# A change to a kernel

A Trainium2 kernel in Tile for eight cores. Each change is traced through the code before it is run; then its result is given, and at the end why.

## The inputs

From the reference program:

~~~python
D_MODEL = 1024
BATCH = 1
SEQ = 2048
DEPTH = 1
HEAD_DIM = 64
A_Q_HEADS = 8
A_KV_HEADS = 2
A_GROUP = A_Q_HEADS // A_KV_HEADS
B_HEADS = 4
B_V_DIM = 2 * HEAD_DIM
A_Q = A_Q_HEADS * HEAD_DIM
A_KV = A_KV_HEADS * HEAD_DIM
B_QK = B_HEADS * 2 * HEAD_DIM
B_V = B_HEADS * B_V_DIM
MIX_WIDTH = A_Q + B_V
IN_WIDTH = A_Q + 2 * A_KV + 2 * B_QK + B_V
D_FF = 4 * D_MODEL
GRID_W = 64
ROPE_THETA = 10000.0
REL_BUCKETS = 32
REL_MAX_DIST = 128
Q_BLOCK = 128
EPS = 1e-6
kernel_name = "hymba_style_gqa_diffattn_encoder_layer"
_drawn_inputs = setup_float32
def setup_float32(seed: int = 0) -> dict:
    key = jax.random.key(0)
    ks = jax.random.split(key, 20)
    f32 = jnp.float32
    nrm = lambda k, shape, s: jax.random.normal(k, shape, f32) * s
    return {
        "x": nrm(ks[0], (BATCH, SEQ, D_MODEL), 1.0),
        "attn_norm_g": 1.0 + nrm(ks[1], (DEPTH, D_MODEL), 0.05),
        "w_in": nrm(ks[2], (DEPTH, D_MODEL, IN_WIDTH), D_MODEL ** -0.5),
        "a_q_norm_g": 1.0 + nrm(ks[3], (DEPTH, HEAD_DIM), 0.05),
        "a_k_norm_g": 1.0 + nrm(ks[4], (DEPTH, HEAD_DIM), 0.05),
        "b_q_norm_g": 1.0 + nrm(ks[5], (DEPTH, HEAD_DIM), 0.05),
        "b_k_norm_g": 1.0 + nrm(ks[6], (DEPTH, HEAD_DIM), 0.05),
        "lambda_q1": nrm(ks[7], (DEPTH, HEAD_DIM), 0.1),
        "lambda_k1": nrm(ks[8], (DEPTH, HEAD_DIM), 0.1),
        "lambda_q2": nrm(ks[9], (DEPTH, HEAD_DIM), 0.1),
        "lambda_k2": nrm(ks[10], (DEPTH, HEAD_DIM), 0.1),
        "b_subln_g": 1.0 + nrm(ks[11], (DEPTH, B_V_DIM), 0.05),
        "rel_bias": nrm(ks[12], (REL_BUCKETS, B_HEADS), 0.5),
        "w_out": nrm(ks[13], (DEPTH, MIX_WIDTH, D_MODEL), MIX_WIDTH ** -0.5),
        "mlp_norm_g": 1.0 + nrm(ks[14], (DEPTH, D_MODEL), 0.05),
        "w_up": nrm(ks[15], (DEPTH, D_MODEL, D_FF), D_MODEL ** -0.5),
        "w_down": nrm(ks[16], (DEPTH, D_FF, D_MODEL), D_FF ** -0.5),
    }
def setup_float32(seed=0):
    import zlib
    import numpy as np
    out = dict(_drawn_inputs(seed))
    spreads = {}
    factors = {'a_q_norm_g': 8.0,
     'a_k_norm_g': 8.0,
     'lambda_k1': 23.44,
     'lambda_q2': 31.866,
     'lambda_k2': 53.156,
     'lambda_q1': 8.0}
    for name, (base, spread) in spreads.items():
        noise = np.random.default_rng([zlib.crc32(name.encode()), seed]).standard_normal(out[name].shape)
        drawn = base * np.exp(spread * noise) if base else spread * noise
        out[name] = __import__('jax').numpy.asarray(drawn.astype(out[name].dtype))
    for name, factor in factors.items():
        out[name] = (out[name] * factor).astype(out[name].dtype)
    return out
def setup_inputs():
    return {k: jnp.asarray(v).astype(jnp.bfloat16) for k, v in setup_float32(0).items()}
~~~

## The kernel

This version passes the check below. Parts that the changes do not touch are left out, as marked.

~~~python
import math
from contextlib import ExitStack
import numpy as np
import ml_dtypes
import concourse.bass as bass
from concourse import mybir
F32 = mybir.dt.float32
BF = mybir.dt.bfloat16
FH = mybir.dt.float16
ACT = mybir.ActivationFunctionType
ALU = mybir.AluOpType
AX = mybir.AxisListType
EPS = 1e-6
LAMBDA_INIT = 0.8 - 0.6 * math.exp(0.0)
GROUPS = [list(range(8))]
LAG = 5
FIRST = 1
def input_shard_spec():
    return {"x": (None, ("core_a", "core_b", "hbm"), None)}
def _rope_tables():
    half = 32
    inv = (1.0 / (np.float32(10000.0) ** (np.arange(0, half, 2, dtype=np.float32) / np.float32(half)))).astype(np.float32)
    pos = np.arange(2048)
    ar = (pos // 64).astype(np.float32)[:, None] * inv[None, :]
    ac = (pos % 64).astype(np.float32)[:, None] * inv[None, :]
    cr, sr, cc, sc = np.cos(ar), np.sin(ar), np.cos(ac), np.sin(ac)
    c = np.concatenate([cr, cr, cc, cc], axis=1)
    s = np.concatenate([-sr, sr, -sc, sc], axis=1)
    return np.concatenate([c, s], axis=1).astype(np.float32)
def _bucket(rel):
    n = np.abs(rel)
    edges = np.array([12, 16, 23, 32, 46, 64, 91])
    large = 8 + (n[..., None] >= edges).sum(-1)
    return (rel > 0) * 16 + np.where(n < 8, n, np.minimum(large, 15))
def _bias_tables():
    t = np.zeros((8, 32, 1032), np.float32)
    for r in range(8):
# ... lines 38 to 47 left out
        for lo, hi, f in ((0, 512, far[r]), (512, 768, far[left]), (768, 1024, far[right])):
            t[r, f, lo:hi] -= 1.0
    return t.reshape(256, 1032).astype(ml_dtypes.bfloat16)
def _far_tables():
    t = np.zeros((8, 32, 2304), np.float32)
    for r in range(8):
        t[r, _bucket(np.arange(2304) - 256 * r - 255), np.arange(2304)] = 1.0
    return t.reshape(256, 2304).astype(ml_dtypes.bfloat16)
def _consts():
    c = np.zeros((128, 256), np.float32)
    c[:, 0:128] = np.eye(128)
    c[:, 128:256] = np.eye(128)[::-1]
    return c.astype(ml_dtypes.bfloat16)
def kernel(tc, ins, outs):
    nc = tc.nc
    out = outs[0]
    E_ = mybir.EngineType
    PE = E_.PE
# ... lines 66 to 72 left out
    wf_d = nc.dram_tensor("bias_line_all", [4, 2304], BF)
# ... lines 74 to 76 left out
    w_d = nc.dram_tensor("bias_line", [4, 1024], BF)
# ... lines 78 to 80 left out
    W = Ws.enter_context(tc.sbuf_pool(name="W", bufs=1, side="right"))
    KVs = ExitStack()
    KV = KVs.enter_context(tc.sbuf_pool(name="KV", bufs=1))
    INs = ExitStack()
    TM = INs.enter_context(tc.sbuf_pool(name="TM", bufs=1, side="right"))
    IN = INs.enter_context(tc.sbuf_pool(name="IN", bufs=1, side="right"))
    PS = es.enter_context(tc.psum_pool(name="PS", bufs=3))
    def b2(name, dt=F32):
        return PS.tile([128, 2, 512] if dt == F32 else [128, 2, 1024], dt, name=name, tag="b2")
    def po(name, dt=F32):
        return PS.tile([128, 2, 512] if dt == F32 else [128, 2, 1024], dt, name=name, tag="o", bufs=1)
    warm = P0.tile([128, 1], F32, name="warm")
    nc.vector.memset(warm[:], 1.0)
    wz = P0.tile([128, 512], BF, name="wz")
    nc.vector.memset(wz[:], 0.0)
    wps = b2("ps_warm")
    def warm_pe(n):
        for _ in range(n):
            nc.tensor.matmul(wps[:, 0, 0:96], lhsT=wz[:, 0:128], rhs=wz[:, 0:96], start=True, stop=True)
    qaug = KV.tile([128, 8, 256], FH, name="qaug")
    kaug = KV.tile([128, 2, 8, 256], FH, name="kaug")
    nc.vector.memset(qaug[64:128], 0.0)
    x_sb = P0.tile([128, 2, 1024], BF, name="x_sb")
    xv = ins["x"][0].rearrange("(t p) d -> p t d", p=128)
    w_in = ins["w_in"][0].rearrange("(c p) n -> p c n", p=128)
    cons = P0.tile([128, 256], BF, name="cons")
    w_kb, w_vb, w_qb = {}, {}, {}
    w_qb[1] = IN.tile([128, 8, 256], BF, name="w_qb1")
    gT = IN.tile([16, 128], BF, name="gT")
    w_kva = IN.tile([128, 8, 256], BF, name="w_kva")
    w_qa = IN.tile([128, 8, 512], BF, name="w_qa")
    for w, k, i in ((w_kb, "kb", 0), (w_vb, "vb", 0), (w_qb, "qb", 0), (w_kb, "kb", 1), (w_vb, "vb", 1)):
        w[i] = IN.tile([128, 8, 256], BF, name="w_%s%d" % (k, i))
    def load_half(w, i, c0):
        nc.sync.dma_start(out=w[i][:], in_=w_in[:, :, c0 + i * 256:c0 + (i + 1) * 256])
    rope = IN.tile([128, 2, 128], F32, name="rope")
    oneh = IN.tile([32, 1032], BF, name="oneh")
    gb = KV.tile([128, 2, 64], BF, name="gb")
    g2 = KV.tile([128, 2], BF, name="g2")
    lamv = KV.tile([128, 4, 64], BF, name="lamv")
    subg = KV.tile([128, 128], BF, name="subg")
    rb = KV.tile([32, 4], BF, name="rb")
    rbs = KV.tile([32, 4], BF, name="rbs")
# ... lines 124 to 130 left out
    nc.gpsimd.dma_start(out=cons[:], in_=cons_d[:, :])
    nc.scalar.preload_act_table_set("natural_log_exp_and_others")
    nc.sync.dma_start(out=gT[0:8, :], in_=ins["attn_norm_g"][0].rearrange("(c p) -> c p", p=128))
    nc.sync.dma_start(out=gT[8:16, :], in_=ins["mlp_norm_g"][0].rearrange("(c p) -> c p", p=128))
    nc.sync.dma_start(out=w_kva[:], in_=w_in[:, :, 512:768])
    nc.gpsimd.dma_start(out=gb[:, 1, :], in_=ins["a_k_norm_g"][0].partition_broadcast(128))
    nc.gpsimd.dma_start(out=gb[:, 0, :], in_=ins["a_q_norm_g"][0].partition_broadcast(128))
    nc.gpsimd.dma_start(out=rb[:], in_=ins["rel_bias"][:, :])
    frow = IN.tile([128, 256], BF, name="frow")
    nc.gpsimd.dma_start(out=frow[:, 0:64], in_=ins["b_q_norm_g"][0].partition_broadcast(128))
    nc.gpsimd.dma_start(out=frow[:, 64:128], in_=ins["b_k_norm_g"][0].partition_broadcast(128))
    nc.gpsimd.dma_start(out=frow[:, 128:256], in_=ins["rel_bias"].rearrange("b h -> (b h)").partition_broadcast(128))
    pid_s = nc.sync.partition_id()
    nc.sync.dma_start(
        out=rope[:], in_=rope_d[bass.ds(pid_s * 256, 256), :].rearrange("(t p) c -> p t c", p=128)
    )
    nc.sync.dma_start(out=w_qa[:], in_=w_in[:, :, 0:512])
    nc.sync.dma_start(out=oneh[:], in_=oneh_d[bass.ds(pid_s * 32, 32), :])
    load_half(w_kb, 0, 1280)
    load_half(w_vb, 0, 1792)
    load_half(w_qb, 0, 768)
    for i, k in enumerate(["b_q_norm_g", "b_k_norm_g"]):
        for c in range(2):
            nc.sync.dma_start(out=g2[c * 64:(c + 1) * 64, i:i + 1], in_=ins[k][0].rearrange("(p o) -> p o", o=1))
    ident, anti = cons[:, 0:128], cons[:, 128:256]
    identh = P0.tile([128, 128], FH, name="identh")
    nc.vector.tensor_copy(out=identh[:], in_=ident)
    onesc = P0.tile([128, 1], BF, name="onesc")
    nc.vector.memset(onesc[:], 1.0)
    recvA = KV.tile([128, 8, 516], FH, name="recvA")
    recvBt = KV.tile([128, 2, 8, 1028], BF, name="recvBt")
    recvB = [recvBt[:, i] for i in range(2)]
    sendA = IN.tile([128, 516], FH, name="sendA")
    sendB = [(IN, KV)[i].tile([128, 1028], BF, name="sendB%d" % i) for i in range(2)]
    vA_s = sendA[:, 256:516].bitcast(BF).rearrange("p (t k e) -> p t k e", t=2, k=2)
    vB_s = [t[:, 512:1028].rearrange("p (t h e) -> p t h e", t=2, h=2) for t in sendB]
    nc.vector.memset(vA_s[:, :, :, 64:65], 1.0)
    for t in vB_s:
        nc.vector.memset(t[:, :, :, 128:129], 1.0)
    qpair = KV.tile([128, 4, 256], FH, name="qpair")
    qbT = KV.tile([128, 4, 256], BF, name="qbT")
    mpad = KV.tile([128, 2, 66], BF, name="mpad")
    mhalf = KV.tile([128, 16], F32, name="mhalf")
    nc.gpsimd.memset(mhalf[:], -0.5)
    nc.gpsimd.memset(mpad[:], 0.0)
    nc.gpsimd.memset(kaug[64:128], 0.0)
    nc.sync.dma_start(out=kaug[64:66].rearrange("p k s t -> p (k s t)"), in_=krow_d[:, :])
    epsc = P0.tile([128, 1], F32, name="epsc")
    nc.vector.memset(epsc[:], EPS)
    def rsqrt_act(ms, n, pool, tag):
        a = pool.tile([128, n], F32, name="rsa", tag=tag)
        nc.scalar.activation(out=a[:], in_=ms, func=ACT.Ln, bias=epsc[:])
        nc.scalar.activation(out=a[:], in_=a[:], func=ACT.Exp, scale=-0.5)
        return a
    gcol = P0.tile([128, 16], F32, name="gcol")
    xT = IN.tile([128, 8, 256], FH, name="xT")
    ssx = TM.tile([128, 2], F32, name="x_ss")
    dgs = [TM.tile([128, 128], FH, name="dg%d" % tb) for tb in range(2)]
    junk = [TM.tile([128, 1024], BF, name="x_sq"), qbT[:].rearrange("p h t -> p (h t)")]
    nc.scalar.activation(out=junk[0][:], in_=x_sb[:, 0, :], func=ACT.Square, scale=1.0 / 32, accum_out=ssx[:, 0:1])
    nc.vector.scalar_tensor_tensor(
        out=junk[1], in0=x_sb[:, 1, :], scalar=1.0 / 1024, in1=x_sb[:, 1, :], op0=ALU.mult, op1=ALU.mult,
        accum_out=ssx[:, 1:2],
    )
    rx = [rsqrt_act(ssx[:, tb:tb + 1], 1, TM, "x%d" % tb) for tb in range(2)]
    pg = po("pg", BF)
    nc.tensor.transpose(pg[:, 0, 0:16], gT[:], ident[0:16, 0:16])
    nc.vector.tensor_scalar(out=dgs[0][:], in0=ident, scalar1=rx[0][:], scalar2=None, op0=ALU.mult)
    nc.vector.tensor_copy(out=gcol[:], in_=pg[:, 0, 0:16])
    nc.vector.tensor_scalar(out=dgs[1][:], in0=ident, scalar1=rx[1][:], scalar2=None, op0=ALU.mult)
    for tb in range(2):
        ps = b2("ps_x%d" % tb)
        flat = ps[:].rearrange("p a b -> p (a b)")
        for c in range(8):
            nc.tensor.matmul(
                flat[:, c * 128:(c + 1) * 128], lhsT=x_sb[:, tb, c * 128:(c + 1) * 128], rhs=dgs[tb][:], start=True, stop=True
            )
        warm_pe((2, 10)[tb])
        nc.vector.tensor_tensor(
            out=xT[:, 0:5, tb * 128:(tb + 1) * 128],
            in0=flat[:, 0:640].rearrange("p (c t) -> p c t", c=5),
            in1=gcol[:, 0:5].unsqueeze(2).to_broadcast([128, 5, 128]),
            op=ALU.mult,
        )
# ... lines 215 to 219 left out
    ropeq = IN.tile([128, 2, 2, 64], FH, name="ropeq")
    ropek = IN.tile([128, 2, 2, 64], FH, name="ropek")
    def fold_rope(tab, gi, scl):
        g = gb[:, gi, :]
        gs = IN.tile([128, 2, 64], F32, name="gs%d" % gi)
        nc.vector.tensor_scalar(out=gs[:, 0, :], in0=g, scalar1=scl, scalar2=None, op0=ALU.mult)
        gv = g.rearrange("p (a b c) -> p a b c", a=2, b=2)
        gw = gs[:, 1, :].rearrange("p (a b c) -> p a b c", a=2, b=2)
        nc.vector.tensor_scalar(out=gw[:, :, 0, :], in0=gv[:, :, 1, :], scalar1=scl, scalar2=None, op0=ALU.mult)
        nc.vector.tensor_scalar(out=gw[:, :, 1, :], in0=gv[:, :, 0, :], scalar1=scl, scalar2=None, op0=ALU.mult)
        nc.vector.tensor_tensor(
            out=tab[:], in0=rope[:].rearrange("p t (a d) -> p t a d", a=2),
            in1=gs[:].unsqueeze(1).to_broadcast([128, 2, 2, 64]), op=ALU.mult
        )
    fold_rope(ropek, 1, 1.0)
    fb = IN.tile([128, 2, 128], F32, name="fb")
    fm = IN.tile([128, 2], F32, name="fm")
    fi = P0.tile([1, 2], I32, name="fi")
    ff = KV.tile([128, 1], F32, name="ff")
# ... lines 239 to 242 left out
    def flag():
        nc.vector.tensor_reduce(out=fm[:], in_=fb[:], axis=AX.X, op=ALU.max, apply_absolute_value=True)
        nc.vector.tensor_scalar(
            out=ff[:], in0=fm[:, 0:1], scalar1=fm[:, 1:2], scalar2=60.0, op0=ALU.add, op1=ALU.is_lt
        )
        nc.gpsimd.tensor_copy(out=fi[:, 0:1], in_=ff[0:1, :])
        nc.gpsimd.tensor_scalar(out=rbs[:], in0=rb[:], scalar1=ff[0:32, :], scalar2=None, op0=ALU.mult)
    def proj(w, n, name, ps=None, part=range(16)):
        if ps is None:
            ps = b2(name)
        for tb in range(2):
            for c in range(8):
                if tb * 8 + c not in part:
                    continue
                nc.tensor.matmul(
                    ps[:, tb, 0:n], lhsT=xT[:, c, tb * 128:(tb + 1) * 128], rhs=w[:, c, 0:n], start=(c == 0), stop=(c == 7)
                )
        return ps
    def hn_sq(src, n, name):
        sq = TM.tile([128, 2, n, 64], F32, name=name + "_sq", tag="sq%d" % n)
        nc.scalar.activation(out=sq[:], in_=src, func=ACT.Square, scale=0.125)
        return sq
    def hn_r(sq, n, name, eng=nc.vector):
        ms = TM.tile([128, 2 * n], F32, name=name + "_ms", tag="ms%d" % n)
        eng.tensor_reduce(
            out=ms[:], in_=sq[:].rearrange("p t h d -> p (t h) d"), axis=AX.X, op=ALU.add
        )
        return rsqrt_act(ms[:], 2 * n, TM, "hn%d" % n)
    def hn_xn(src, r, n, name, dt):
        xn = TM.tile([128, 2, n, 64], dt, name=name + "_xn", tag="xn%d%s" % (n, dt))
        rv = r[:].rearrange("p (t h) -> p t h", t=2)
        nc.vector.tensor_tensor(
            out=xn[:], in0=src, in1=rv.unsqueeze(3).to_broadcast([128, 2, n, 64]), op=ALU.mult
        )
        return xn
    def do_rope(xn, tab, n, name):
        t1 = TM.tile([128, 2, n, 64], FH, name=name + "_t1", tag="t1%d" % n)
        t2 = TM.tile([128, 2, n, 64], FH, name=name + "_t2", tag="t2%d" % n)
        if n == 8:
            ob = TM.tile([128, 4, 2, 2, 64], FH, name=name + "_ro", tag="ro%d" % n)
        else:
            ob = TM.tile([128, 2, n, 64], FH, name=name + "_ro", tag="ro%d" % n)
        for tb in range(2):
            nc.vector.tensor_tensor(
                out=t1[:, tb], in0=xn[:, tb], in1=tab[:, tb, 0, :].unsqueeze(1).to_broadcast([128, n, 64]), op=ALU.mult
            )
            xw = xn[:, tb].rearrange("p n (a b c) -> p n a b c", a=2, b=2)
            tv = t2[:, tb].rearrange("p n (a b c) -> p n a b c", a=2, b=2)
            sv = tab[:, tb, 1, :].rearrange("p (a b c) -> p a b c", a=2, b=2)
            for b in range(2):
                nc.vector.tensor_tensor(
                    out=tv[:, :, :, b, :],
                    in0=xw[:, :, :, 1 - b, :],
                    in1=sv[:, :, b, :].unsqueeze(1).to_broadcast([128, n, 2, 16]),
                    op=ALU.mult,
                )
        if n == 8:
            for tb in range(2):
                nc.vector.tensor_tensor(
                    out=ob[:].rearrange("p j t k d -> p t k j d")[:, tb],
                    in0=t1[:, tb].rearrange("p (k j) d -> p k j d", k=2),
                    in1=t2[:, tb].rearrange("p (k j) d -> p k j d", k=2), op=ALU.add
                )
        else:
            nc.vector.tensor_tensor(out=ob[:], in0=t1[:], in1=t2[:], op=ALU.add)
        return ob
    PA = KVs.enter_context(tc.sbuf_pool(name="PA", bufs=2))
    mps = {}
    def a_max(g):
        j, u = g // 8, g % 8
        tb, ch = u // 4, u % 4
        if ch == 0:
            mps[j, tb] = PA.tile([128, 2, 4], F32, name="mp", tag="mp")
        mp = mps[j, tb]
        ps = b2("ps_mx")
        for kk in range(2):
            nc.tensor.matmul(
                ps[:, kk, :],
                lhsT=qpair[kk * 64:(kk + 1) * 64, j, tb * 128:(tb + 1) * 128],
                rhs=recvA[kk * 64:(kk + 1) * 64, ch * 2:ch * 2 + 2, 0:256],
                start=True,
                stop=True,
            )
        nc.vector.tensor_reduce(out=mp[:, :, ch], in_=ps[:], axis=AX.X, op=ALU.max)
        if ch == 3:
            nc.vector.tensor_reduce(out=mpad[:, tb, 64:66], in_=mp[:], axis=AX.X, op=ALU.max)
    def a_aug(j, tb, ps=None):
        if ps is None:
            ps = b2("ps_mt")
        nc.tensor.matmul(ps[0:66, 0, 0:128], lhsT=mpad[:, tb, :], rhs=ident, start=True, stop=True)
        nc.vector.tensor_scalar(
            out=qaug[64:66, :, tb * 128:(tb + 1) * 128].rearrange("p (k j) q -> p k j q", k=2)[:, :, j, :],
            in0=ps[64:66, 0, 0:128].unsqueeze(1).to_broadcast([2, 2, 128]),
            scalar1=-1.0 / 64, scalar2=None, op0=ALU.mult,
        )
    def hv(ps, n):
        return ps[:, :, 0:n * 64].rearrange("p t (h d) -> p t h d", h=n)
    def transpose8(tp, bank, src, idt):
        for tb in range(2):
            xf = src[:, tb].rearrange("p n d -> p (n d)")
            for h in range(4):
                nc.tensor.transpose(
                    tp[:, bank, h * 256 + tb * 128:h * 256 + (tb + 1) * 128], xf[:, h * 128:(h + 1) * 128], idt
                )
    def bias_lines():
        wl = IN.tile([4, 1024], BF, name="wl")
        ps = b2("p_w")
        for i in range(2):
            nc.tensor.matmul(ps[0:4, i, :], lhsT=rbs[:], rhs=oneh[:, i * 512:(i + 1) * 512], start=True, stop=True)
        nc.scalar.activation(out=wl[:], in_=ps[0:4].rearrange("p a b -> p (a b)"), func=ACT.Exp)
        nc.sync.dma_start(out=w_d[:, :], in_=wl[:])
    cfar = KV.tile([128, 4, 8], F32, name="cfar")
    ebias = KV.tile([128, 4, 768], BF, name="ebias")
    def near_bias():
        w = w_d[:, :]
        for i, y in enumerate((129, 1, 257, 129, 513, 769)):
            nc.sync.dma_start(
                out=ebias[:, :, i * 128:(i + 1) * 128], in_=bass.AP(w.tensor, w.offset + y, [[1, 128], [1024, 4], [1, 128]])
            )
    def half_copy(ps, name, into=None):
        pc, sq = into or (
            TM.tile([128, 2, 4, 64], F32, name=name + "_pc", tag="hpc", bufs=3)[:],
            TM.tile([128, 2, 4, 64], F32, name=name + "_sq", tag="hsq", bufs=2)[:],
        )
        nc.scalar.copy(out=pc, in_=hv(ps, 4))
        nc.scalar.activation(out=sq, in_=pc, func=ACT.Square, scale=0.125)
        return pc, sq
    def half_ms_pool(sq):
        sq = sq.rearrange("p t h d -> p (t h) d")
        n = 32
        while n:
            nc.gpsimd.tensor_tensor(out=sq[:, :, 0:n], in0=sq[:, :, 0:n], in1=sq[:, :, n:2 * n], op=ALU.add)
            n //= 2
        return sq[:, :, 0]
    def half_ms(sq, name):
        ms = TM.tile([128, 8], F32, name=name + "_ms")
        nc.vector.tensor_reduce(out=ms[:], in_=sq.rearrange("p t h d -> p (t h) d"), axis=AX.X, op=ALU.add)
        return ms[:]
    def half_apply(pc, ms, name, pool=TM):
        r = rsqrt_act(ms, 8, pool, name)
        xn = pool.tile([128, 2, 4, 64], BF, name=name + "_xn")
        for tb in range(2):
            nc.gpsimd.tensor_tensor(
                out=xn[:, tb], in0=pc[:, tb], in1=r[:, tb * 4:tb * 4 + 4].unsqueeze(2).to_broadcast([128, 4, 64]), op=ALU.mult
            )
        return xn
    def kb_send(i, xk, tp=None):
        if tp is None:
            tp = po("tp_kb")
        for tb in range(2):
            for h in range(2):
                nc.tensor.matmul(
                    tp[:, 0, h * 256 + tb * 128:h * 256 + (tb + 1) * 128],
                    lhsT=xk[:, tb, h * 2:h * 2 + 2].rearrange("p n d -> p (n d)"), rhs=ident, start=True, stop=True,
                )
        (nc.vector.tensor_copy if i else nc.scalar.copy)(out=sendB[i][:, 0:512], in_=tp[:, 0, 0:512])
        cc.remote_dma_broadcast_einops(recvB[i], sendB[i][:], remote_sem=semB[i], repeat="R p f -> S p R f")
        cc.wait_inc(semB[i], 16, acquire=[recvB[i]])
    def vb_copy(i, ps):
        nc.scalar.copy(out=vB_s[i][:, :, :, 0:128], in_=ps[:, :, 0:256].rearrange("p t (h e) -> p t h e", h=2))
    def qb_transpose(i, xq, tp=None):
        if tp is None:
            tp = po("tp_qb")
        for tb in range(2):
            for h in range(2):
                nc.tensor.matmul(
                    tp[:, 0, h * 256 + tb * 128:h * 256 + (tb + 1) * 128],
                    lhsT=xq[:, tb, h * 2:h * 2 + 2].rearrange("p n d -> p (n d)"), rhs=anti, start=True, stop=True,
                )
        dst = qbT[:, i * 2:i * 2 + 2, :].rearrange("p h t -> p (h t)")
        if i:
            nc.vector.tensor_scalar(out=dst, in0=tp[:, 0, :], scalar1=gqz[:], scalar2=None, op0=ALU.mult)
        else:
            nc.scalar.activation(out=dst, in_=tp[:, 0, :], func=ACT.Copy, scale=gqz[:])
    rbb = IN.tile([32, 4, 128], BF, name="rbb")
    def far_bias():
        ps = po("p_cf")
        for h in range(4):
            nc.tensor.matmul(ps[:, 0, h * 8:h * 8 + 8], lhsT=rbb[:, h, :], rhs=oneh[:, 1024:1032], start=True, stop=True)
        nc.scalar.activation(out=cfar[:].rearrange("p h r -> p (h r)"), in_=ps[:, 0, 0:32], func=ACT.Exp)
    ccs = ExitStack()
# ... lines 424 to 432 left out
    def proj_qa(tb, cs):
        for c in cs:
            nc.tensor.matmul(
                pqa[tb][:, 0, :], lhsT=xT[:, c, tb * 128:(tb + 1) * 128], rhs=w_qa[:, c, :], start=(c == 0), stop=(c == 7)
            )
# ... lines 438 to 440 left out
    qsq = [TM.tile([128, 8, 64], F32, name="qa_sq%d" % tb, tag="qsq%d" % tb) for tb in range(2)]
    qms = [TM.tile([128, 8], F32, name="qa_ms%d" % tb) for tb in range(2)]
    qxn = [TM.tile([128, 8, 64], FH, name="qa_xn%d" % tb) for tb in range(2)]
    qro = [TM.tile([128, 4, 2, 64], FH, name="qa_ro%d" % tb) for tb in range(2)]
    def qa_sq(tb):
        nc.scalar.activation(out=qsq[tb][:], in_=hq[tb], func=ACT.Square, scale=0.125)
    def qa_ms(tb):
        nc.vector.tensor_reduce(out=qms[tb][:], in_=qsq[tb][:], axis=AX.X, op=ALU.add)
    def qa_xn(tb, r):
        nc.vector.tensor_tensor(out=qxn[tb][:], in0=hq[tb], in1=r[:].unsqueeze(2).to_broadcast([128, 8, 64]), op=ALU.mult)
    def qa_rope(tb):
        t1, t2 = qa_products(tb)
        qa_add(tb, t1, t2)
    def qa_products(tb):
        t1 = TM.tile([128, 8, 64], FH, name="qa_t1", tag="qa_t1")
        t2 = TM.tile([128, 8, 64], FH, name="qa_t2", tag="qa_t2")
        nc.vector.tensor_tensor(
            out=t1[:], in0=qxn[tb][:], in1=ropeq[:, tb, 0, :].unsqueeze(1).to_broadcast([128, 8, 64]), op=ALU.mult
        )
        xw = qxn[tb][:].rearrange("p n (a b c) -> p n a b c", a=2, b=2)
        tv = t2[:].rearrange("p n (a b c) -> p n a b c", a=2, b=2)
        sv = ropeq[:, tb, 1, :].rearrange("p (a b c) -> p a b c", a=2, b=2)
        for b in range(2):
            nc.vector.tensor_tensor(
                out=tv[:, :, :, b, :], in0=xw[:, :, :, 1 - b, :],
                in1=sv[:, :, b, :].unsqueeze(1).to_broadcast([128, 8, 2, 16]), op=ALU.mult,
            )
        return t1, t2
    def qa_add(tb, t1, t2):
        nc.vector.tensor_tensor(
            out=qro[tb][:].rearrange("p j k d -> p k j d"), in0=t1[:].rearrange("p (k j) d -> p k j d", k=2),
            in1=t2[:].rearrange("p (k j) d -> p k j d", k=2), op=ALU.add
        )
    def qa_transpose(tb):
        tp = po("tp_qp", FH)
        for j in range(4):
            nc.tensor.transpose(
                tp[:, 0, j * 128:(j + 1) * 128], qro[tb][:, j].rearrange("p k d -> p (k d)"), identh[:]
            )
        nc.scalar.copy(
            out=qpair[:, :, tb * 128:(tb + 1) * 128], in_=tp[:, 0, 0:512].rearrange("p (j q) -> p j q", j=4)
        )
# ... lines 483 to 487 left out
    for tb in range(2):
        nc.tensor.transpose(tp[:, 0, tb * 128:(tb + 1) * 128], kr[:, tb].rearrange("p n d -> p (n d)"), identh[:])
    proj_qa(1, range(5, 8))
    nc.vector.tensor_copy(out=sendA[:, 0:256], in_=tp[:, 0, 0:256])
# ... lines 492 to 502 left out
    rq1 = rsqrt_act(qms[1][:], 8, TM, "qa1")
    nc.gpsimd.tensor_copy(out=rbb[:], in_=rbs[:].unsqueeze(2).to_broadcast([32, 4, 128]))
    nc.sync.dma_start(out=kaug[0:64, 0], in_=recvA[0:64, :, 0:256])
    nc.sync.dma_start(out=kaug[0:64, 1], in_=recvA[64:128, :, 0:256])
# ... lines 507 to 518 left out
    qa_transpose(1)
    nc.sync.dma_start(out=qaug[0:64, 0:4, :], in_=qpair[0:64, :, :])
    nc.sync.dma_start(out=qaug[0:64, 4:8, :], in_=qpair[64:128, :, :])
    load_half(w_qb, 1, 768)
    a_max(1)
# ... lines 524 to 530 left out
    gqk = KV.tile([128, 1], F32, name="gqk")
    nc.gpsimd.tensor_tensor(out=gqk[:], in0=g2[:, 0:1], in1=g2[:, 1:2], op=ALU.mult)
    gqz = KV.tile([128, 1], F32, name="gqz")
# ... lines 534 to 538 left out
    pkb = proj(w_kb[1], 256, "p_kb", po("p_kb"), range(0, 8))
    a_aug(0, 0)
    proj(w_kb[1], 256, "p_kb", pkb, range(8, 16))
    msq = half_ms(sqq, "qb0")
# ... lines 543 to 547 left out
    neglam = KV.tile([128, 1], F32, name="neglam")
    subz = KV.tile([128, 128], BF, name="subz")
    gate_t = P0.tile([1, 1], BF, name="gate")
    w_out_sb = W.tile([128, 8, 1024], BF, name="w_out_sb")
    def late_consts():
        lp = KV.tile([128, 2, 64], F32, name="lp")
        ls = KV.tile([128, 2], F32, name="ls")
        le = KV.tile([128, 2], F32, name="le")
        nc.vector.tensor_tensor(out=lp[:], in0=lamv[:, 0:2, :], in1=lamv[:, 2:4, :], op=ALU.mult)
        nc.vector.tensor_reduce(out=ls[:], in_=lp[:], axis=AX.X, op=ALU.add)
        nc.scalar.activation(out=le[:], in_=ls[:], func=ACT.Exp)
        nc.gpsimd.tensor_tensor(out=neglam[:], in0=le[:, 1:2], in1=le[:, 0:1], op=ALU.subtract)
        nc.gpsimd.tensor_scalar(out=neglam[:], in0=neglam[:], scalar1=-LAMBDA_INIT, scalar2=None, op0=ALU.add)
        nc.gpsimd.tensor_scalar(out=subz[:], in0=subg[:], scalar1=ff[:], scalar2=None, op0=ALU.mult)
    kept = {}
    def lead_work(v, o):
        if v == 0:
            kept["xq0"] = half_apply(pcq, msq, "qb0")
            kept["v"] = proj(w_vb[1], 256, "p_vb", po("p_vb"), range(0, 8))
        elif v == 1:
            proj(w_vb[1], 256, "p_vb", kept["v"], range(8, 16))
            vb_copy(1, kept["v"])
            kept["mk"] = half_ms_pool(ck[1])
        elif v == 2:
            qb_transpose(0, kept["xq0"])
            a_max(7)
            bias_lines()
            near_bias()
            kept["q"] = proj(w_qb[1], 256, "p_qb", po("p_qb"), range(0, 4))
        elif v == 3:
            proj(w_qb[1], 256, "p_qb", kept["q"], range(4, 13))
            kept["xk"] = half_apply(ck[0], kept["mk"], "kb1", KV)
            open_pools()
        elif v == 4:
            proj(w_qb[1], 256, "p_qb", kept["q"], range(13, 16))
            pc, sq = [mixed[:, i].bitcast(F32).rearrange("p (t h d) -> p t h d", t=2, h=4) for i in range(2)]
            nc.vector.tensor_copy(out=pc, in_=hv(kept["q"], 4))
            nc.vector.scalar_tensor_tensor(out=sq, in0=pc, scalar=0.015625, in1=pc, op0=ALU.mult, op1=ALU.mult)
            kept["c"] = pc, sq
        elif v == 5:
            kept["mq"] = half_ms_pool(kept["c"][1])
        elif v == 6:
            kb_send(1, kept["xk"], o)
            ccs.close()
        elif v == 7:
            kept["xq"] = half_apply(kept["c"][0], kept["mq"], "qb1", KV)
        elif v == 9:
            qb_transpose(1, kept["xq"], o)
        elif v == 8:
            load_rest()
            late_consts()
    w_up_sb = {}
    w_up = ins["w_up"][0].rearrange("(c p) n -> p c n", p=128)
    def load_up(pool, i, gate=True):
        t = pool.tile([128, 8, 1024], BF, name="w_up_sb%d" % i)
        if gate:
            nc.gpsimd.tensor_copy(out=t[0:1, 0, 0:1], in_=gate_t[:])
        nc.sync.dma_start(out=t[:], in_=w_up[:, :, i * 1024:(i + 1) * 1024])
        w_up_sb[i] = t
# ... lines 607 to 609 left out
    def open_pools():
        INs.close()
        U = Us.enter_context(tc.sbuf_pool(name="U", bufs=1, side="right", reuse_waits="tile"))
        pools["U"] = U
        pools["PB"] = ATs.enter_context(tc.sbuf_pool(name="PB", bufs=2, side="right", reuse_waits="tile"))
    def load_rest():
        nc.gpsimd.tensor_copy(out=gate_t[:], in_=sendB[1][0:1, 0:1])
        nc.gpsimd.tensor_copy(out=w_out_sb[0:1, 0, 0:1], in_=gate_t[:])
        nc.sync.dma_start(out=w_out_sb[:], in_=ins["w_out"][0].rearrange("(c p) n -> p c n", p=128))
        load_up(pools["U"], 0)
        load_up(pools["U"], 1)
    mixed = P0.tile([128, 2, 1024], BF, name="mixed")
    slow = P0.tile([128, 2, 512], BF, name="slow")
# ... lines 623 to 629 left out
    def b_scores(h, s):
        if s == 0:
            ptB[h] = pools["PB"].tile([128, 8, 2, 2, 256], BF, name="ptB", tag="ptB")
        pt = ptB[h]
        st = b2("stB")
        for kt in range(2):
            for c in range(2):
                nc.tensor.matmul(
                    st[:, c, kt * 256:(kt + 1) * 256],
                    lhsT=recvB[h // 2][c * 64:(c + 1) * 64, s, (h % 2) * 256 + kt * 128:(h % 2) * 256 + kt * 128 + 128],
                    rhs=qbT[c * 64:(c + 1) * 64, h, :],
                    start=True,
                    stop=True,
                )
        nc.scalar.activation(
# ... lines 645 to 648 left out
    def b_vscale(h):
        for t in range(2):
            vo = 512 + t * 258 + (h % 2) * 129
            v = recvB[h // 2][:, :, vo:vo + 129]
            nc.gpsimd.tensor_tensor(
                out=v, in0=v, in1=cfar[:, h, :].unsqueeze(2).to_broadcast([128, 8, 129]), op=ALU.mult
            )
    def b_fix(h):
        pt = ptB[h]
        def fix(eng, sl, kt0, kt1, q0, q1, e0, e1):
            a = pt[:, bass.ds(sl, 1), :, kt0:kt1, q0:q1].rearrange("p s c k q -> p (s c) (k q)")
            e = ebias[:, h, e0:e1].unsqueeze(1).to_broadcast([128, 2, e1 - e0])
            eng.tensor_tensor(out=a, in0=a, in1=e, op=ALU.mult)
        (dv, sm, _, _), (gp, _, sl_, sr) = slots[nc.vector], slots[nc.gpsimd]
        fix(dv, sm, 0, 2, 0, 256, 0, 512)
        fix(gp, sl_, 1, 2, 0, 128, 512, 640)
        fix(gp, sr, 0, 1, 128, 256, 640, 768)
    started = set()
    uid = [0]
    def acc(o, bank, ap, lhsT, rhs, last):
        key = (uid[0], bank)
        nc.tensor.matmul(
            ap, lhsT=lhsT, rhs=rhs, start=key not in started, stop=last, skip_group_check=True
        )
        started.add(key)
    def b_pv(h, s, o):
        pt = ptB[h]
        for kt in range(2):
            vofs = 512 + kt * 258 + (h % 2) * 129
            for i in range(4):
                bank, ofs = (0, i * 129) if i < 3 else (1, 0)
                acc(
                    o, bank, o[:, bank, ofs:ofs + 129], pt[:, s, i // 2, kt, (i % 2) * 128:(i % 2 + 1) * 128],
                    recvB[h // 2][:, s, vofs:vofs + 129], s == 7 and kt == 1,
                )
    osBs = {}
    def b_evac(h, o):
        os_ = PA.tile([128, 4, 129], F32, name="osB", tag="osB", bufs=2)
        nc.vector.tensor_copy(out=os_[:, 0:3, :], in_=o[:, 0, 0:387].rearrange("p (i e) -> p i e", i=3))
        nc.vector.tensor_copy(out=os_[:, 3, :], in_=o[:, 1, 0:129])
        osBs[h] = os_
    def b_post(h, dst=None, gain=None):
        os_ = osBs[h]
        if dst is None:
            dst, gain = mixed[:, :, 512 + h * 128:512 + (h + 1) * 128], subz
        r = PA.tile([128, 4], F32, name="rB", tag="rB")
        nc.vector.reciprocal(out=r[:], in_=os_[:, :, 128])
# ... lines 696 to 698 left out
        ob = PA.tile([128, 2, 128], F32, name="obB", tag="obB", bufs=1)
        for qb in range(2):
            t = PA.tile([128, 128], F32, name="tB", tag="tB")
# ... lines 702 to 707 left out
        yc = PA.tile([128, 2, 128], F32, name="ycB", tag="ycB", bufs=1)
        nc.vector.tensor_scalar(out=yc[:], in0=ob[:], scalar1=-(2.0 ** 72), scalar2=2.0 ** 72, op0=ALU.max, op1=ALU.min)
        yield
        sq = PA.tile([128, 2, 128], F32, name="sqB", tag="sqB", bufs=1)
        nc.vector.scalar_tensor_tensor(out=sq[:], in0=yc[:], scalar=2.0 ** -64, in1=yc[:], op0=ALU.mult, op1=ALU.mult)
        yield
        ss = PA.tile([128, 2], F32, name="ssB", tag="ssB")
        nc.vector.tensor_reduce(out=ss[:], in_=sq[:], axis=AX.X, op=ALU.add)
        yield
        fin = PA.tile([128, 2], F32, name="finB", tag="finB")
# ... lines 718 to 721 left out
        ms = PA.tile([128, 2], F32, name="msB", tag="msB")
# ... lines 723 to 726 left out
        rr = PA.tile([128, 2], F32, name="rrB", tag="rrB")
# ... lines 728 to 731 left out
        for qb in range(2):
            nc.vector.scalar_tensor_tensor(
                out=dst[:, qb, :], in0=ob[:, qb, :], scalar=rr[:, qb:qb + 1],
                in1=gain[:], op0=ALU.mult, op1=ALU.mult,
            )
            yield
    ptA = {}
    def a_scores(j, u):
        tb, kv, half = u // 4, (u // 2) % 2, u % 2
        h = kv * 4 + j
        st = b2("stA")
        for i in range(8):
            nc.tensor.matmul(
                st[:, i // 4, (i % 4) * 128:(i % 4 + 1) * 128],
                lhsT=kaug[:, kv, half * 4 + i // 2, (i % 2) * 128:(i % 2 + 1) * 128],
                rhs=qaug[:, h, tb * 128:(tb + 1) * 128],
                start=True,
                stop=True,
            )
        pt = PA.tile([128, 8, 128], BF, name="ptA", tag="ptA", bufs=LAG + 3)
# ... lines 752 to 755 left out
    def a_pv(j, u, o):
        tb, kv, half = u // 4, (u // 2) % 2, u % 2
        pt = ptA[j, u]
        ofs = 129 + (kv * 2 + tb) * 65
        for i in range(8):
            vofs = 256 + (i % 2) * 130 + kv * 65
            acc(
                o, 1, o[:, 1, ofs:ofs + 65], pt[:, i, :],
                recvA[:, half * 4 + i // 2, vofs:vofs + 65].bitcast(BF), half == 1 and i == 7,
            )
    def a_evac(j, o):
        ov = o[:, 1, 129:389].rearrange("p (k t e) -> p t k e", k=2, t=2)
        r = PA.tile([128, 2, 2], F32, name="rA", tag="rA")
        nc.vector.reciprocal(out=r[:], in_=ov[:, :, :, 64])
        nc.vector.tensor_tensor(
            out=mixA[:, :, :, j, :], in0=ov[:, :, :, 0:64], in1=r[:].unsqueeze(3).to_broadcast([128, 2, 2, 64]), op=ALU.mult
        )
    mixT = P0.tile([128, 8, 256], BF, name="mixT")
    xps = {}
    def xacc(d, cs):
        if d // 4 not in xps:
            xps[d // 4] = b2("x1T%d" % (d // 4))
        t = xps[d // 4]
        uid[0] = 100 + d // 4
        ap = t[:, (d % 4) // 2, (d % 2) * 256:(d % 2 + 1) * 256]
        for c in cs:
            if c < 0:
                for tb in range(2):
                    acc(t, (d % 4) // 2, ap[:, tb * 128:(tb + 1) * 128], x_sb[:, tb, d * 128:(d + 1) * 128], ident, False)
            else:
                acc(t, (d % 4) // 2, ap, w_out_sb[:, c, d * 128:(d + 1) * 128], mixT[:, c, :], c == 7)
    def mix_t(c0, n):
        tp = b2("tp_mix")
        flat = tp[:].rearrange("p a b -> p (a b)")
        for c in range(c0, c0 + n):
            for tb in range(2):
                nc.tensor.matmul(
                    flat[:, (c - c0) * 256 + tb * 128:(c - c0) * 256 + (tb + 1) * 128],
                    lhsT=mixed[:, tb, c * 128:(c + 1) * 128], rhs=ident if c < 4 else anti, start=True, stop=True,
                )
        nc.scalar.copy(out=mixT[:, c0:c0 + n, :].rearrange("p c t -> p (c t)"), in_=flat[:, 0:n * 256])
    with two:
        o = None
        post = None
        for w in range(-LAG, 33):
            v = w + LAG
            if v == 0:
                lead = ExitStack()
                lead.enter_context(tc.manual_schedule(engines={E_.Activation, E_.DVE}))
            if v == 10:
                lead.close()
            st_, u = w // 8, w % 8
            gms = [v + 4] if v < 3 else [v + 5]
            for gm in gms[:1] if w >= FIRST else ():
                if gm < 32:
                    a_max(gm)
            if 0 <= w < 32:
                b_scores(st_, u)
            if v < 32:
                a_scores(v // 8, v % 8)
            for gm in gms[1:] if w >= FIRST else gms:
                if gm < 32:
                    a_max(gm)
            if w >= 0 and u == 1:
                o = po("acc")
            uid[0] = st_ if u > 0 else st_ - 1
            if w >= 1:
                sl, ul = (w - 1) // 8, (w - 1) % 8
                a_pv(sl, ul, o)
                if sl >= 1:
                    for sb in {0: (), 1: (0,), 2: (1,), 3: (2,), 4: (3,), 5: (4, 5), 6: (6,), 7: (7,)}[ul]:
                        b_pv(sl - 1, sb, o)
            if u == 0 and w > 0:
                a_evac(st_ - 1, o)
                if st_ >= 2:
                    b_evac(st_ - 2, o)
                    post = b_post(st_ - 2)
            if u >= 2 and post is not None:
                for _ in range(4):
                    next(post, None)
            if w >= 0 and u == 1 and st_ < 4:
                b_vscale(st_)
            if v % 4 == 3 and v < 31:
                a_aug((v + 1) // 8, ((v + 1) // 4) % 2, o if 1 <= w < 8 else None)
            lead_work(v, o)
            if w >= 0 and u == 7 and st_ < 4:
                b_fix(st_)
    safe = nc.values_load(
        fi[:, 0:1], min_val=0, max_val=1, skip_runtime_bounds_check_because="a comparison's result is 0 or 1"
    )
    with tc.If(safe == 0, preferred_fallthrough_block=False), tc.sbuf_pool(name="SL", bufs=1, side="right") as SL:
        s1 = pools["PB"].tile([128, 8192], BF, name="s1", tag="ptB")
        onef, wlf = s1[0:32, 0:2304], s1[0:4, 2304:4608]
        nc.sync.dma_start(out=onef, in_=onef_d[bass.ds(pid_s * 32, 32), :])
        ps = b2("ps_sl")
        tp = b2("tp_sl", BF)
        for i in range(5):
            n = min(512, 2304 - i * 512)
            nc.tensor.matmul(ps[0:4, 0, 0:n], lhsT=rb[:], rhs=onef[:, i * 512:i * 512 + n], start=True, stop=True)
            nc.vector.tensor_copy(out=wlf[:, i * 512:i * 512 + n], in_=ps[0:4, 0, 0:n])
        nc.sync.dma_start(out=wf_d[:, :], in_=wlf)
        cm = SL.tile([128, 2], F32, name="cm")
        nc.vector.memset(cm[:], 0.0)
        for c in range(2):
            nc.vector.tensor_scalar(
                out=cm[c * 64:(c + 1) * 64, c:c + 1], in0=gqk[c * 64:(c + 1) * 64, :], scalar1=64.0, scalar2=None,
                op0=ALU.mult,
            )
        hf4 = SL.tile([128, 4, 2176], BF, name="hf4")
        nc.sync.dma_start(out=hf4[:], in_=bass.AP(wf_d[:, :].tensor, 0, [[1, 128], [2304, 4], [1, 2176]]))
        ra = recvA[:].rearrange("p r f -> p (r f)").bitcast(BF)
        sf, pf = s1[:, 0:4096].bitcast(F32), s1[:, 4096:6144]
        pt = s1[:, 6144:8192].rearrange("p (k q) -> p k q", k=16)
        kf = ra[:, 0:2048].rearrange("p (s k) -> p s k", s=8)
        vf = ra[:, 2048:2048 + 2064].rearrange("p (s t e) -> p s t e", s=8, t=2)
        hf = kaug[:].rearrange("p k s t -> p (k s t)").bitcast(BF)[:, 0:2048]
        osf = qaug[:].rearrange("p h t -> p (h t)").bitcast(F32)[:, 0:516].rearrange("p (i e) -> p i e", i=4)
        osBs[4] = osf
        yf = SL.tile([128, 2, 128], BF, name="yf")
        qz = SL.tile([128, 128], BF, name="qz")
        mx = SL.tile([128, 3], F32, name="mx")
        with tc.For_i(0, 2) as g, tc.For_i(0, 2) as hh:
            nc.vector.tensor_copy(out=kf, in_=recvBt[:, bass.ds(g, 1), :, bass.ds(hh * 256, 256)])
            for kt in range(2):
                nc.vector.tensor_copy(
                    out=vf[:, :, kt, :], in_=recvBt[:, bass.ds(g, 1), :, bass.ds(hh * 129 + (512 + kt * 258), 129)]
                )
            with tc.For_i(0, 2) as c, tc.For_i(0, 2) as qb:
# ... lines 884 to 888 left out
                for b in range(2):
                    for a in range(2):
                        k0 = b * 2 + a
                        nc.tensor.matmul(
                            ps[:, a, :], lhsT=qz[:], rhs=kf[:, 2 * k0:2 * k0 + 2, :], start=True, stop=False
                        )
                        nc.tensor.matmul(
                            ps[:, a, :], lhsT=ident, rhs=hf[:, k0 * 512:(k0 + 1) * 512], start=False, stop=True
                        )
                    nc.scalar.copy(out=sf[:, b * 1024:(b + 1) * 1024], in_=ps[:].rearrange("p a k -> p (a k)"))
                nc.vector.tensor_reduce(out=mx[:, 0:1], in_=sf, axis=AX.X, op=ALU.max)
                nc.vector.tensor_scalar(out=mx[:, 1:2], in0=mx[:, 0:1], scalar1=-1.0, scalar2=None, op0=ALU.mult)
                nc.scalar.activation(out=pf, in_=sf, func=ACT.Exp, bias=mx[:, 1:2])
                for kt in range(16):
                    nc.tensor.transpose(
                        tp[:, kt // 8, (kt % 8) * 128:(kt % 8 + 1) * 128], pf[:, kt * 128:(kt + 1) * 128], ident
                    )
                nc.vector.tensor_copy(out=pt.rearrange("p k q -> p (k q)"), in_=tp[:].rearrange("p a b -> p (a b)"))
                for kt in range(16):
                    nc.tensor.matmul(
                        ps[:, 0, 0:129], lhsT=pt[:, kt, :], rhs=vf[:, kt // 2, kt % 2, :], start=(kt == 0), stop=(kt == 15)
                    )
# ... lines 911 to 944 left out
    ML = es.enter_context(tc.sbuf_pool(name="ML", bufs=1, reuse_waits="tile"))
    MT = es.enter_context(tc.sbuf_pool(name="MT", bufs=2, reuse_waits="tile"))
    hT = ML.tile([128, 8, 256], BF, name="hT")
    sqT = ML.tile([128, 8, 256], BF, name="sqT")
    x1b = ML.tile([128, 8, 256], BF, name="x1b")
    x1 = ML.tile([128, 2, 1024], F32, name="x1")
    for d in range(8):
        ap = xps[d // 4][:, (d % 4) // 2, (d % 2) * 256:(d % 2 + 1) * 256]
        if d % 2:
            nc.scalar.activation(out=hT[:, d, :], in_=ap, func=ACT.Copy, scale=gcol[:, 8 + d:9 + d])
        else:
            nc.vector.tensor_scalar(out=hT[:, d, :], in0=ap, scalar1=gcol[:, 8 + d:9 + d], scalar2=None, op0=ALU.mult)
    for i in range(2):
# ... lines 958 to 961 left out
        )
    load_up(ML, 2, False)
    load_up(ML, 3, False)
    w_dn = []
    for i in range(4):
        t = ML.tile([128, 8, 1024], BF, name="w_dn%d" % i)
# ... lines 968 to 971 left out
    uT = ML.tile([128, 32, 256], BF, name="uT")
    def up(f4):
        ps = b2("ps_u")
# ... lines 975 to 977 left out
        for k, c in order:
            f = f4 * 4 + k
            nc.tensor.matmul(
                ps[:, k // 2, (k % 2) * 256:(k % 2 + 1) * 256],
                lhsT=w_up_sb[f // 8][:, c, (f % 8) * 128:(f % 8 + 1) * 128],
                rhs=hT[:, c, :],
                start=(c == 0 and (f4 > 0 or k % 2 == 0)),
                stop=(c == 7),
                skip_group_check=(f4 == 0),
            )
        ur = MT.tile([128, 1024], BF, name="ur", tag="ur")
# ... lines 989 to 992 left out
    r2 = P0.tile([128, 2], F32, name="r2")
    with tc.manual_schedule(engines={PE}):
        up(0)
        up(1)
        ps = po("ps_ss")
        for tb in range(2):
            for c in range(8):
                nc.tensor.matmul(
                    ps[:, 0, tb:tb + 1], lhsT=sqT[:, c, tb * 128:(tb + 1) * 128], rhs=onesc[:],
                    start=(c == 0), stop=(c == 7),
# ... lines 1003 to 1005 left out
        for tb in range(2):
            tp = po("tp_x1", BF)
            for c in range(8):
                nc.tensor.transpose(tp[:, 0, c * 128:(c + 1) * 128], x1b[:, c, tb * 128:(tb + 1) * 128], ident)
            nc.vector.tensor_copy(out=x1[:, tb, :], in_=tp[:, 0, :])
            up(2 + tb)
        for f4 in range(4, 8):
            up(f4)
    ysb = ML.tile([128, 2, 1024], BF, name="ysb")
    Us.close()
    YP = es.enter_context(tc.sbuf_pool(name="YP", bufs=1, side="right", reuse_waits="tile"))
    pieces = [(0, 0, 512), (0, 512, 512), (1, 0, 256), (1, 256, 256), (1, 512, 256), (1, 768, 128), (1, 896, 128)]
    yall = [YP.tile([128, 8, n], BF, name="yall%d" % i) for i, (_, _, n) in enumerate(pieces)]
    with tc.collective(replica_groups=GROUPS, shared_outs=[y[:] for y in yall], sems=len(pieces)) as cc:
        for i, (tb, d0, n) in enumerate(pieces):
            ps = b2("ps_d")
            for f in range(32):
                nc.tensor.matmul(
                    ps[:, 0, 0:n], lhsT=uT[:, f, tb * 128:(tb + 1) * 128], rhs=w_dn[f // 8][:, f % 8, d0:d0 + n],
                    start=(f == 0), stop=(f == 31),
# ... lines 1026 to 1040 left out
~~~

## The check

Each version is built for the chip and then run in the instruction-level simulator with its race detector on. The run must end, and the outputs must be finite and agree with the reference within bounds. A version can fail by a data race, a semaphore race, a deadlock, NaN or inf, wrong values, a read of memory that it has not written, or a refusal by the build. The simulator fills memory that was never written with NaN and refuses most reads of bytes that still belong to an earlier tile. Tile gives a tile its slot at its first write; tiles of one tag take their slots in the order in which the code first writes them, while other ready work may be reordered; a deadlock over slots is found when the kernel is built.

## Change 1, to the kernel above

~~~diff
--- before.py
+++ after.py
@@ -169,7 +169,7 @@
         nc.vector.memset(t[:, :, :, 128:129], 1.0)
     qpair = KV.tile([128, 4, 256], FH, name="qpair")
     qbT = KV.tile([128, 4, 256], BF, name="qbT")
-    mpad = KV.tile([128, 2, 66], BF, name="mpad")
+    mpad = KV.tile([128, 2, 98], BF, name="mpad")
     mhalf = KV.tile([128, 16], F32, name="mhalf")
     nc.gpsimd.memset(mhalf[:], -0.5)
     nc.gpsimd.memset(mpad[:], 0.0)
@@ -308,6 +308,7 @@
         return ob
     PA = KVs.enter_context(tc.sbuf_pool(name="PA", bufs=2))
     mps = {}
+    MP = (64, 96)
     def a_max(g):
         j, u = g // 8, g % 8
         tb, ch = u // 4, u % 4
@@ -325,14 +326,27 @@
             )
         nc.vector.tensor_reduce(out=mp[:, :, ch], in_=ps[:], axis=AX.X, op=ALU.max)
         if ch == 3:
-            nc.vector.tensor_reduce(out=mpad[:, tb, 64:66], in_=mp[:], axis=AX.X, op=ALU.max)
-    def a_aug(j, tb, ps=None):
+            nc.vector.tensor_reduce(out=mpad[:, tb, MP[tb]:MP[tb] + 2], in_=mp[:], axis=AX.X, op=ALU.max)
+    def a_aug(j, tb, ps=None, spare=False):
+        p = MP[tb]
+        dst = qaug[64:66, :, tb * 128:(tb + 1) * 128].rearrange("p (k j) q -> p k j q", k=2)[:, :, j, :]
+        if spare:
+            for i in range(2):
+                nc.tensor.matmul(
+                    ps[0:p + 2, i, 400:464], lhsT=mpad[:, tb, 0:p + 2], rhs=ident[:, i * 64:(i + 1) * 64],
+                    start=False, stop=True, skip_group_check=True,
+                )
+            nc.vector.tensor_scalar(
+                out=dst.rearrange("p k (i q) -> p k i q", i=2),
+                in0=ps[p:p + 2, :, 400:464].unsqueeze(1).to_broadcast([2, 2, 2, 64]),
+                scalar1=-1.0 / 64, scalar2=None, op0=ALU.mult,
+            )
+            return
         if ps is None:
             ps = b2("ps_mt")
-        nc.tensor.matmul(ps[0:66, 0, 0:128], lhsT=mpad[:, tb, :], rhs=ident, start=True, stop=True)
+        nc.tensor.matmul(ps[0:p + 2, 0, 0:128], lhsT=mpad[:, tb, 0:p + 2], rhs=ident, start=True, stop=True)
         nc.vector.tensor_scalar(
-            out=qaug[64:66, :, tb * 128:(tb + 1) * 128].rearrange("p (k j) q -> p k j q", k=2)[:, :, j, :],
-            in0=ps[64:66, 0, 0:128].unsqueeze(1).to_broadcast([2, 2, 128]),
+            out=dst, in0=ps[p:p + 2, 0, 0:128].unsqueeze(1).to_broadcast([2, 2, 128]),
             scalar1=-1.0 / 64, scalar2=None, op0=ALU.mult,
         )
     def hv(ps, n):
@@ -836,7 +850,7 @@
             if w >= 0 and u == 1 and st_ < 4:
                 b_vscale(st_)
             if v % 4 == 3 and v < 31:
-                a_aug((v + 1) // 8, ((v + 1) // 4) % 2, o if 1 <= w < 8 else None)
+                a_aug((v + 1) // 8, ((v + 1) // 4) % 2, o if w >= 1 else None, w >= 8)
             lead_work(v, o)
             if w >= 0 and u == 7 and st_ < 4:
                 b_fix(st_)
~~~

### Trace

1. The diff, hunk by hunk.
   - `mpad` widens from `[128, 2, 66]` to `[128, 2, 98]` BF in pool KV.
   - `MP = (64, 96)` is a new Python tuple.
   - `a_max` writes its two maxima at columns `MP[tb]:MP[tb] + 2` instead of 64:66.
   - `a_aug` gains `spare`. The ordinary branch uses `p + 2` output rows and reads rows `p:p + 2`. The spare branch issues two 64-column matmuls with `start=False` into columns 400:464 of banks 0 and 1 of `ps`, then one DVE op into `qaug[64:66]`.
   - The loop call passes `o if w >= 1 else None` and `w >= 8`. From w = 8 on, tag "b2" is no longer used by `a_aug`.

2. `mpad` bytes. `nc.gpsimd.memset(mpad[:], 0.0)` covers the wider tile, so columns 0:64 and the unused pair of each half are zero. For tb=0 the stationary operand is `mpad[:, 0, 0:66]` with the maxima in 64:66. For tb=1 it is `mpad[:, 1, 0:98]` with 64:96 zero and the maxima in 96:98. No uninitialised column is read. Growth is 128 bytes a partition; the total cannot be formed from the printed lines.

3. When the calls happen. `v % 4 == 3 and v < 31` gives v = 3, 7, 11, 15, 19, 23, 27, so w = -2, 2, 6, 10, 14, 18, 22. The arguments (j, tb) are (0,1), (1,0), (1,1), (2,0), (2,1), (3,0), (3,1). At w = -2 `ps` is None and `b2` is taken. At w = 2 and 6 `ps` is `o` with spare False, as before. At w = 10, 14, 18, 22 the spare branch runs. Those four have u = 2 or 6, and `o = po("acc")` ran at w = 9 or 17, so `o` is always a live tile.

4. Do columns 400:464 collide with anything in `o`? `b_pv` uses bank 0 at 0, 129, 258, each 129 wide, ending at 387, and bank 1 at 0:129. `a_pv` uses bank 1 from 129 + (kv*2+tb)*65, ending at 129 + 260 = 389. `kb_send` and `qb_transpose` use `o` only at v = 6 and 9, which is w = 1 and 4, before any spare call. Columns 400:464 belong to nobody else.

5. `start=False` needs clear written-bits there. Has each bank had its opening matmul in this tile? At w = 9, (sl, ul) = (1, 0): `a_pv(1, 0, o)` issues with key (1, 1) not in `started`, so `start=True` on bank 1; the `b_pv` tuple is empty. At w = 10, ul = 1: `b_pv(0, 0, o)` issues key (1, 0) with `start=True` on bank 0, and only later in the same trip comes `a_aug`. Both openers write 128 partitions. The Trainium skill on PSUM says `first_mm` clears the whole 2 KiB bank over every quadrant written, whatever columns it writes. Bits at 400:464 are therefore clear in all four quadrants of both banks. For w = 18 the same holds with uid 2: bank 1 opened at w = 17, bank 0 at w = 18 by `b_pv(1, 0, o)`.

6. Could the spare matmul be placed ahead of the opener? The existing `acc` also depends on order among disjoint columns of a bank: i = 1 and 2 in bank 0 have `start=False` and rely on i = 0. Tile tracks dependencies by bank, and two TensorE instructions keep queue order; matmuls start and complete in program order on that engine. What `two` contains is in left-out lines. The bank-level ordering supports the printed sequence.

7. The second spare call in one tile, w = 14, tb = 1. The first, at w = 10, wrote rows 0:66, quadrants 0 to 2, and set bits there for columns 400:464. Does the second add onto stale numbers? It writes rows 0:98. Rows 0:96 accumulate, but the added values are zero columns of `mpad[:, 1]`, and nobody reads them. Rows 96:98 lie in quadrant 3, which the first call never touched: 66 rounds up to 96. Those bits are still clear, provided nothing else wrote 400:464, which step 4 showed. So rows 96:98 are overwritten with the maxima. Had tb=1 stayed at row 64, the sum of two maxima would result; the offset 96 avoids exactly that. Per-element bits give the same answer.

8. Does the spare matmul disturb the open accumulations? With `start=False` it clears nothing, and it sets bits only on columns 400:464. Later `b_pv` and `a_pv` matmuls have their key in `started` and keep adding. The next tile (w = 17) reopens both banks with new keys, so the bits left at 400:464 in all quadrants are cleared before w = 18.

9. Values. Half i gives out[m, n] = mpad[i*64 + n, m], from `ident[:, i * 64:(i + 1) * 64]`. Bank i holds queries i*64 to i*64+63. The DVE input `ps[p:p + 2, :, 400:464]` is [2, 2, 64], unsqueezed and broadcast to [2, 2, 2, 64] as p, k, i, q. `dst` is p, k, 128, split as `(i q)` with i = 2. Row r of the source is kv group r in both versions. The order matches and each product with the identity is exact.

10. Operand legality. The DVE has one PSUM input at partition 64 or 96 and an SBUF output at 64, two partitions each. For tb=1 the start quadrants differ between input and output; the Trainium skill's Vector rules treat the quadrant of an input and of the output separately and restrict only two SBUF inputs. Here there is one tensor input and immediates. Two banks in one read are allowed. The matmul has M = 98 from partition 0 and N = 64 within one bank.

11. Engine collisions. The DVE reads banks 0 and 1 while more PV matmuls for those banks follow. Tile serialises any same-bank pair of two engines within a tensor, so the read waits for the spare matmuls and the next `acc` waits for the read. Reading columns while other columns of the bank are mid-group is permitted when synchronised. `skip_group_check=True` stands on the spare matmuls, as on `acc`.

12. Can the waits close a cycle? The spare matmuls need the `a_max` reduction with ch = 3. For (2,0), g = 19 is issued at v = 14; for (2,1), g = 23 at v = 18; for (3,0), g = 27 at v = 22; for (3,1), g = 31 at v = 26. Each is one trip earlier than its `a_aug`. The overwrite of `mpad[:, tb]` by the next j comes at least three trips later and is tracked. The DVE op waits on the PE, and the PE's next `o` matmul waits on it; nothing earlier in either queue needs a later item. `o` takes no extra slot, and "b2" is asked for less.

13. Consumers. `a_scores(2, 0)` runs at v = 16 and reads `qaug[:, 2, 0:128]`, written at v = 15 under the same rows 64:66. The tb=1 half is first read at u = 4, v = 20, after v = 19. `a_scores` is partly left out, but its matmul operands are printed and unchanged.

14. Weighing. No failing step was found. The riskiest access is the DVE read of rows 96:98 after an accumulating matmul at w = 14 and 22. It closes on `MP = (64, 96)` with the per-quadrant bits, and on the openers issued by `acc` at w = 9/10 and 17/18. Residual doubt lies in a builder or simulator objection to reading a bank whose other groups are open, which no printed line shows. The forecast is a pass.

Verdict before the run: it passes the check (chance of passing: 85 in 100).

### Result

The version read memory that it had not written, or went out of bounds.

~~~text
concourse.bass_interp.WorkerFailure: Worker process crashed during simulation: 1 (exit code 1), 2 (exit code 1), 3 (exit code 1), 4 (exit code 1), 5 (exit code 1), 6 (exit code 1), 7 (exit code 1), 8 (exit code 1)
Worker 1 raised RuntimeError: Attempt to read data for psum tensor acc_1111 (id: 69) accessed memory that's potentially conflicting with
- acc_824 (line 91, id: 44)
(The other workers' errors are in this exception's `raised`, and on stderr.)
~~~

## Trying a fix

The message: a read of `acc_1111` met bytes still belonging to the earlier tile `acc_824`. A matmul with `start=False` reads wherever the written-bit is set. The tb=0 spare call at w = 10 writes rows 0:66 of columns 400:464, but bits are set for whole 32-partition quadrants, as the Trainium skill's PSUM page says, so rows 66:96 are marked without being written. At w = 14 the tb=1 call writes rows 0:98 and accumulates onto them. In bank 0 they last held `kb_send` and `qb_transpose` output, which fills columns 0:512 of the earlier `o`. Step 7 counted rows 0:96 as harmless because nobody reads the result; the accumulation itself reads. The width `0:p + 2` sets this off; w = 18 and 22 repeat it. Both calls must cover the same rows: `mpad` supplies zeros for all 98.

~~~diff
--- before.py
+++ after.py
@@ -334,5 +334,5 @@
             for i in range(2):
                 nc.tensor.matmul(
-                    ps[0:p + 2, i, 400:464], lhsT=mpad[:, tb, 0:p + 2], rhs=ident[:, i * 64:(i + 1) * 64],
+                    ps[0:98, i, 400:464], lhsT=mpad[:, tb, :], rhs=ident[:, i * 64:(i + 1) * 64],
                     start=False, stop=True, skip_group_check=True,
                 )
~~~

The tb=0 call now writes rows 0:98, with zeros in 66:98, and the tb=1 call adds only onto rows written in that tile. Rows 96:98 become zero plus the maxima, which is exact. Rows 98:128 get bits but no later matmul touches them before the next openers. No space or slot is added. The remaining risk is PE order ahead of the openers, which likely rests on the left-out definition of `two`, and the read of a bank with open groups. Chance of passing: 86 in 100.

The patched version passed the check.

The run confirms that covering rows 0:98 in both spare calls clears the refusal, in the simulator and not on a chip. This cures the fault: each accumulated row is now written in the same tile. No part of the change is given up. "Both calls must cover the same rows" is too strong: the tb=0 call needs only rows 0:96, since rows 96:98 have clear bits. In bank 0 the stale rows last held `qb_transpose` output alone: it ran at w = 4 and overwrote what `kb_send` had put in the same columns at w = 1. That the openers run on the PE ahead of the spare calls may rest on the left-out lines that set up `two`, which this text cannot check.

## Why change 1 failed

The deciding rule, from the Trainium skill's PSUM page, is that bits are set per 32-partition quadrant and column, while inactive partitions keep their data. Before the change, `a_aug` used only `start=True` matmuls, which overwrite instead of adding, and from w = 8 on it took a "b2" tile, so rows 66:96 were never accumulated onto.

On a chip (not run), the stale sums stay in rows 66:96. The DVE reads only 64:66 at w = 10 and 96:98 at w = 14, the latter in a quadrant with clear bits. Only the checker objects.

The trace in hindsight. Step 7 went wrong at the exact place. It wrote "66 rounds up to 96" and "Rows 0:96 accumulate, but the added values are zero columns", then closed because nobody reads those rows. It had the set bits in hand and did not ask who had written the data under them. The stated check refuses a read of bytes still belonging to an earlier tile, and `po` uses tag "o" with `bufs=1`, so an earlier tile's bytes lie there.

Its sentence "Per-element bits give the same answer" does not carry over to the read: with per-element bits, rows 66:96 would have been overwritten. The values in rows 96:98 agree either way, and that part of the step stands. Step 14 named rows 96:98 as riskiest, when rows 66:96 were.

Step 14's other doubt, an objection to reading a bank whose other groups are open, did not come true: the patched version still makes that read and passed.

One smaller slip did not cause this failure. Step 8 said the old bits are cleared before w = 18; for bank 0 they are cleared in the w = 18 trip itself, by `b_pv(1, 0, o)` ahead of the spare call.

To carry over. When matmuls with `start=False` write the same PSUM columns with growing row counts, round each earlier count up to a multiple of 32 and check that every row that the later matmul covers and whose bit is set was written by this tile, because accumulating into it is a read even if its result is never used.
